# A change to a kernel

A Trainium2 kernel in Tile for eight cores. Each change is traced through the code before it is run; then its result is given, and at the end why.

## The reference

~~~python
import math
import jax, jax.numpy as jnp
from jax import lax
import numpy as np
D_MODEL = 1024
BATCH = 1
SEQ = 1024
DEPTH = 1
N_META = 16
BLOCK = 128
D_FF = 2816
EPS = 1e-6
NEG_INF = -1e30
MLA_HEADS = 8
MLA_Q_RANK = 256
MLA_KV_RANK = 128
MLA_NOPE_DIM = 64
MLA_ROPE_DIM = 32
MLA_QK_DIM = MLA_NOPE_DIM + MLA_ROPE_DIM
MLA_V_DIM = 64
ROPE_THETA = 10000.0
FOX_HEADS = 8
FOX_HEAD_DIM = 64
D_MIX = MLA_HEADS * MLA_V_DIM + FOX_HEADS * FOX_HEAD_DIM
IN_SPLITS = (MLA_Q_RANK, MLA_KV_RANK, MLA_ROPE_DIM, 3 * FOX_HEADS * FOX_HEAD_DIM, FOX_HEADS)
D_IN = sum(IN_SPLITS)
kernel_name = "hymba_mla_fox_macaron"
def rms_norm(x, g):
    xf = x.astype(jnp.float32)
    y = xf * lax.rsqrt(jnp.mean(xf * xf, axis=-1, keepdims=True) + EPS)
    return (y * g.astype(jnp.float32)).astype(x.dtype)
def swiglu(x, w_gate, w_up, w_down):
    return (jax.nn.silu(x @ w_gate) * (x @ w_up)) @ w_down
def rope(x, pos):
    half = x.shape[-1] // 2
    inv_freq = 1.0 / (ROPE_THETA ** (jnp.arange(half, dtype=jnp.float32) / half))
    ang = pos.astype(jnp.float32)[:, None] * inv_freq[None, :]
    cos = jnp.cos(ang)[None, :, None, :].astype(x.dtype)
    sin = jnp.sin(ang)[None, :, None, :].astype(x.dtype)
    x1, x2 = x[..., :half], x[..., half:]
    return jnp.concatenate([x1 * cos - x2 * sin, x2 * cos + x1 * sin], axis=-1)
def block_causal_attention(q, k, v, scale, key_valid, cum=None):
    L = q.shape[1]
    outs = []
    for i in range(L // BLOCK):
        q0, q1 = i * BLOCK, (i + 1) * BLOCK
        s = jnp.einsum('bqhd,bkhd->bhqk', q[:, q0:q1], k[:, :q1],
                       preferred_element_type=jnp.float32) * scale
        if cum is not None:
            cq = jnp.transpose(cum[:, q0:q1], (0, 2, 1))[:, :, :, None]
            ck = jnp.transpose(cum[:, :q1], (0, 2, 1))[:, :, None, :]
            s = s + (cq - ck)
        q_pos = q0 + jnp.arange(BLOCK)
        k_pos = jnp.arange(q1)
        mask = (k_pos[None, :] <= q_pos[:, None]) & key_valid[None, :q1]
        s = jnp.where(mask[None, None], s, NEG_INF)
        p = jax.nn.softmax(s, axis=-1).astype(v.dtype)
        outs.append(jnp.einsum('bhqk,bkhd->bqhd', p, v[:, :q1]))
    return jnp.concatenate(outs, axis=1)
def hybrid_mixer(u, pos, key_valid, w_in, g_cq, w_uq, g_ckv, w_ukv, g_q_mla, g_k_mla,
                 b_forget, g_q_fox, g_k_fox, w_out):
    B, L, _ = u.shape
    proj = u @ w_in
    offs = [int(o) for o in np.cumsum(IN_SPLITS)[:-1]]
    c_q, c_kv, k_pe, fox_qkv, f_logit = jnp.split(proj, offs, axis=-1)
    q = (rms_norm(c_q, g_cq) @ w_uq).reshape(B, L, MLA_HEADS, MLA_QK_DIM)
    q = rms_norm(q, g_q_mla)
    q = jnp.concatenate([q[..., :MLA_NOPE_DIM], rope(q[..., MLA_NOPE_DIM:], pos)], axis=-1)
    kv = (rms_norm(c_kv, g_ckv) @ w_ukv).reshape(B, L, MLA_HEADS, MLA_NOPE_DIM + MLA_V_DIM)
    k_nope, v = kv[..., :MLA_NOPE_DIM], kv[..., MLA_NOPE_DIM:]
    k_pe_b = jnp.broadcast_to(k_pe[:, :, None, :], (B, L, MLA_HEADS, MLA_ROPE_DIM))
    k = rms_norm(jnp.concatenate([k_nope, k_pe_b], axis=-1), g_k_mla)
    k = jnp.concatenate([k[..., :MLA_NOPE_DIM], rope(k[..., MLA_NOPE_DIM:], pos)], axis=-1)
    o_mla = block_causal_attention(q, k, v, 1.0 / math.sqrt(MLA_QK_DIM), key_valid)
    fq, fk, fv = jnp.split(fox_qkv.reshape(B, L, 3, FOX_HEADS, FOX_HEAD_DIM), 3, axis=2)
    fq = rms_norm(fq[:, :, 0], g_q_fox)
    fk = rms_norm(fk[:, :, 0], g_k_fox)
    fv = fv[:, :, 0]
    log_f = jax.nn.log_sigmoid(f_logit.astype(jnp.float32) + b_forget.astype(jnp.float32))
    cum = jnp.cumsum(log_f, axis=1)
    o_fox = block_causal_attention(fq, fk, fv, 1.0 / math.sqrt(FOX_HEAD_DIM), key_valid, cum)
    o = jnp.concatenate([o_mla.reshape(B, L, MLA_HEADS * MLA_V_DIM),
                         o_fox.reshape(B, L, FOX_HEADS * FOX_HEAD_DIM)], axis=-1)
    return o @ w_out
def setup_float32(seed: int = 0) -> dict:
    key = jax.random.key(0)
    ks = jax.random.split(key, 24)
    f32 = jnp.float32
    def nrm(k, shape, fan_in):
        return jax.random.normal(k, shape, f32) * (fan_in ** -0.5)
    def gain(k, n):
        return 1.0 + 0.02 * jax.random.normal(k, (DEPTH, n), f32)
    return {
        "x": jax.random.normal(ks[0], (BATCH, SEQ, D_MODEL), f32),
        "meta_tokens": jax.random.normal(ks[1], (N_META, D_MODEL), f32),
        "g_ffn1": gain(ks[2], D_MODEL),
        "w1_gate": nrm(ks[3], (DEPTH, D_MODEL, D_FF), D_MODEL),
        "w1_up": nrm(ks[4], (DEPTH, D_MODEL, D_FF), D_MODEL),
        "w1_down": nrm(ks[5], (DEPTH, D_FF, D_MODEL), D_FF),
        "g_mix": gain(ks[6], D_MODEL),
        "w_in": nrm(ks[7], (DEPTH, D_MODEL, D_IN), D_MODEL),
        "g_cq": gain(ks[8], MLA_Q_RANK),
        "w_uq": nrm(ks[9], (DEPTH, MLA_Q_RANK, MLA_HEADS * MLA_QK_DIM), MLA_Q_RANK),
        "g_ckv": gain(ks[10], MLA_KV_RANK),
        "w_ukv": nrm(ks[11], (DEPTH, MLA_KV_RANK, MLA_HEADS * (MLA_NOPE_DIM + MLA_V_DIM)), MLA_KV_RANK),
        "g_q_mla": gain(ks[12], MLA_QK_DIM),
        "g_k_mla": gain(ks[13], MLA_QK_DIM),
        "b_forget": jax.random.uniform(ks[14], (DEPTH, FOX_HEADS), f32, 1.0, 4.0),
        "g_q_fox": gain(ks[15], FOX_HEAD_DIM),
        "g_k_fox": gain(ks[16], FOX_HEAD_DIM),
        "w_out": nrm(ks[17], (DEPTH, D_MIX, D_MODEL), D_MIX),
        "g_ffn2": gain(ks[18], D_MODEL),
        "w2_gate": nrm(ks[19], (DEPTH, D_MODEL, D_FF), D_MODEL),
        "w2_up": nrm(ks[20], (DEPTH, D_MODEL, D_FF), D_MODEL),
        "w2_down": nrm(ks[21], (DEPTH, D_FF, D_MODEL), D_FF),
    }
def reference_float32(x, meta_tokens, g_ffn1, w1_gate, w1_up, w1_down, g_mix, w_in, g_cq, w_uq,
              g_ckv, w_ukv, g_q_mla, g_k_mla, b_forget, g_q_fox, g_k_fox, w_out,
              g_ffn2, w2_gate, w2_up, w2_down):
    B = x.shape[0]
    pad = BLOCK - N_META
    meta = jnp.broadcast_to(meta_tokens.astype(x.dtype)[None], (B, N_META, D_MODEL))
    h = jnp.concatenate([jnp.zeros((B, pad, D_MODEL), x.dtype), meta, x], axis=1)
    L = h.shape[1]
    idx = jnp.arange(L)
    key_valid = idx >= pad
    pos = jnp.maximum(idx - pad, 0).astype(jnp.int32)
    for l in range(DEPTH):
        h = h + 0.5 * swiglu(rms_norm(h, g_ffn1[l]), w1_gate[l], w1_up[l], w1_down[l])
        h = h + hybrid_mixer(rms_norm(h, g_mix[l]), pos, key_valid, w_in[l], g_cq[l], w_uq[l],
                             g_ckv[l], w_ukv[l], g_q_mla[l], g_k_mla[l], b_forget[l],
                             g_q_fox[l], g_k_fox[l], w_out[l])
        h = h + 0.5 * swiglu(rms_norm(h, g_ffn2[l]), w2_gate[l], w2_up[l], w2_down[l])
    return h[:, BLOCK:]
_drawn_inputs = setup_float32
def setup_float32(seed=0):
    import zlib
    import numpy as np
    out = dict(_drawn_inputs(seed))
    spreads = {}
    factors = {'g_ffn1': 6.248,
     'g_mix': 6.399,
     'g_cq': 8.0,
     'g_ckv': 8.0,
     'g_q_mla': 8.0,
     'g_k_mla': 8.0,
     'g_q_fox': 8.0,
     'g_k_fox': 8.0,
     'g_ffn2': 7.596}
    for name, (base, spread) in spreads.items():
        noise = np.random.default_rng([zlib.crc32(name.encode()), seed]).standard_normal(out[name].shape)
        drawn = base * np.exp(spread * noise) if base else spread * noise
        out[name] = __import__('jax').numpy.asarray(drawn.astype(out[name].dtype))
    for name, factor in factors.items():
        out[name] = (out[name] * factor).astype(out[name].dtype)
    return out
def setup_inputs():
    return {k: jnp.asarray(v).astype(jnp.bfloat16) for k, v in setup_float32(0).items()}
def reference(**inputs):
    out = reference_float32(**{k: v.astype(jnp.float32) for k, v in inputs.items()})
    return jax.tree.map(lambda v: v.astype(jnp.bfloat16), out)
~~~

## The kernel

This version passes the check below. Parts that the changes do not touch are left out, as marked.

~~~python
import math
import numpy as np
import concourse.tile as tile
from concourse import mybir, bass
from concourse.masks import make_identity
from concourse.libnrt import logical_to_physical_core_id, PhysicalAddress
F32 = mybir.dt.float32
F16 = mybir.dt.float16
BF = mybir.dt.bfloat16
ACT = mybir.ActivationFunctionType
ALU = mybir.AluOpType
AX = mybir.AxisListType
# ... lines 13 to 22 left out
CS = 64.0
SM, SF = 258, 200
O_QM, O_KM, O_VM = 0, 96, 192
O_FQ, O_FK, O_FV, O_LF = 0, 66, 132, 198
# ... lines 27 to 34 left out
def _tables():
# ... lines 36 to 39 left out
    return np.concatenate([c, c, -s, s], axis=1).astype(np.float32)
def kernel(tc, ins, outs):
    nc = tc.nc
    out = outs[0]
    V, S, P, T, SY = nc.vector, nc.scalar, nc.gpsimd, nc.tensor, nc.sync
# ... lines 45 to 51 left out
    def fill(ps, n, first, behind):
        for _ in range(n):
            m = T.matmul(ps, lhsT=first[:, 0:128], rhs=first, start=True, stop=True)
            if behind is not None:
                dep_ns(m, behind)
            behind = m
        return behind
    def dep_ns(a, b):
        tc.add_manual_dep(
# ... lines 61 to 63 left out
            reason="order",
# ... lines 65 to 68 left out
    with (
        tc.sbuf_pool(name="const", bufs=1) as cp,
# ... lines 71 to 73 left out
    ):
        class Top:
            def __init__(self, base, end):
                self.o, self.end = base, end
            def tile(self, shape, dtype, name, tag=None):
                n = 4 if dtype == F32 else 2
                for d in shape[1:]:
                    n *= d
                n = (n + 31) // 32 * 32
                t = wp.tile(shape, dtype, name=name, offset=self.o)
                self.o += n
                assert self.o <= self.end, (name, self.o, self.end)
                return t
        TOP, END = 106496, 151552
# ... lines 88 to 91 left out
        xo = cp.tile([128, D], BF, name="xo")
        xs = ins["x"][0]
        gr1 = cp.tile([8, 128], BF, name="gr1")
# ... lines 95 to 100 left out
        idb = cp.tile([128, 128], BF, name="idb")
        make_identity(nc, idb[:])
        winv = ins["w_in"][0].rearrange("(k p) f -> p k f", p=128)
        gr2 = cp.tile([23, 128], BF, name="gr2")
# ... lines 105 to 110 left out
        S.dma_start(out=xo[:], in_=xs[bass.ds(own, 128), :])
        csx = cp.tile([128, 64], F32, name="csx")
        P.dma_start(out=csx[:], in_=table[bass.ds(pid * 128 + 16, 128), :])
        csm = cp.tile([16, 64], F32, name="csm")
        P.dma_start(out=csm[:], in_=table[0:16, :])
        grow = cp.tile([128, 2, 32], BF, name="grow")
        P.dma_start(out=grow[:, 0, :], in_=ins["g_q_mla"][0, 64:96].partition_broadcast(128))
        P.dma_start(out=grow[:, 1, :], in_=ins["g_k_mla"][0, 64:96].partition_broadcast(128))
        bfx = cp.tile([128, 8], BF, name="bfx")
        P.dma_start(out=bfx[:], in_=ins["b_forget"][0].partition_broadcast(128))
        wm = cp.tile([128, KT, 130], BF, name="wm")
        wkvm = cp.tile([128, 128], BF, name="wkvm")
        bfm = cp.tile([16, 1], BF, name="bfm")
        P.dma_start(out=bfm[:], in_=ins["b_forget"][0, bass.ds(pid, 1)].partition_broadcast(16))
# ... lines 125 to 170 left out
        off_mix = off
        idh = cp.tile([128, 128], F16, name="idh")
        V.tensor_copy(idh[:], idb[:])
        idn = cp.tile([128, 128], F16, name="idn")
        V.tensor_scalar(out=idn[:], in0=idb[:], scalar1=-1.0 / CS, scalar2=None, op0=ALU.mult)
        idf = cp.tile([128, 128], F32, name="idf")
        V.tensor_copy(idf[:], idb[:])
        eps = cp.tile([128, 1], F32, name="eps")
        V.memset(eps[:], EPS)
        pre0 = S.preload_act_table_set("natural_log_exp_and_others")
        ones = cp.tile([128, 3, 128], BF, name="ones")
# ... lines 182 to 187 stand in the diff
        V.memset(wz[:], 0.0)
# ... lines 189 to 194 stand in the diff
        P.affine_select(out=mq[:], in_=zz[:], pattern=[[-1, 128]], compare_op=ALU.is_ge,
                        fill=-1e30, base=0, channel_multiplier=1)
        mk = cp.tile([128, 128], BF, name="mk")
        P.affine_select(out=mk[:], in_=zz[:], pattern=[[1, 128]], compare_op=ALU.is_ge,
                        fill=-1e30, base=0, channel_multiplier=-1)
        sndF = xsp.tile([128, 8, SF], F16, name="sndF")
        sndM = xsp.tile([128, 8, SM], F16, name="sndM")
        P.memset(sndM[:, :, O_VM + 64:O_VM + 66], 1.0)
        P.memset(sndF[:, :, O_FQ + 64:O_FQ + 66], CS)
        P.memset(sndF[:, :, O_FK + 64:O_FK + 66], 0.0)
        P.memset(sndF[:, :, O_FV + 64:O_FV + 66], 1.0)
        QQ = ap.tile([128, 2, 1024], F16, name="QQ")
        K = [ap.tile([128, 1040], F16, name=f"K{h}") for h in range(2)]
        Vm = [ap.tile([128, 66], F16, name=f"Vm{h}") for h in range(2)]
        KM = [ap.tile([128, 128], F16, name=f"KM{h}") for h in range(2)]
        hT = ap.tile([128, KT, 144], F32, name="hT")
        gc = cp.tile([128, 23], F32, name="gc")
        gc1 = cp.tile([128, 8], F32, name="gc1")
        gf = cp.tile([128, 2], F32, name="gf")
        def rstd_of(dst, src, scale):
            l = S.activation(dst, src, ACT.Ln, bias=eps[0:src.shape[0], :], scale=scale)
            return l, S.activation(dst, dst, ACT.Exp, scale=-0.5)
        with (
            tc.psum_pool(name="ps1", bufs=2) as ps1,
        ):
            fp = Top(TOP, TOP + 31584)
            uT = fp.tile([128, KT, NF1], F16, name="uT")
            pg = ps1.tile([128, 8], BF, name="pg", tag="misc")
            T.transpose(pg[:], gr1[:], idb[0:8, 0:8])
# ... lines 224 to 232 left out
            V.scalar_tensor_tensor(out=junk[:], in0=xa[:], scalar=1.0, in1=xa[:], op0=ALU.mult,
                                   op1=ALU.mult, accum_out=ss[:, 0:1])
            junk2 = fp.tile([128, D], BF, name="junk2", tag="junk")
            S.activation(junk2[:], xb[:], ACT.Square, accum_out=ss[:, 1:2])
            rstd_of(rs[:, 0:2], ss[:, 0:2], 1.0 / D)
            junk3 = fp.tile([16, D], BF, name="junk3", tag="junk")
            dg = [fp.tile([128, 128], F16, name="dga"), fp.tile([128, 128], F16, name="dgb"),
                  fp.tile([16, 16], F16, name="dgm")]
            for i in range(2):
                V.tensor_scalar(out=dg[i][:], in0=idb[:], scalar1=rs[:, i:i + 1], scalar2=None, op0=ALU.mult)
            V.scalar_tensor_tensor(out=junk3[:], in0=xm[:], scalar=1.0, in1=xm[:], op0=ALU.mult,
                                   op1=ALU.mult, accum_out=ss[0:16, 2:3])
            _, e1 = rstd_of(rs[0:16, 2:3], ss[0:16, 2:3], 1.0 / D)
            V.tensor_scalar(out=dg[2][:], in0=idb[0:16, 0:16], scalar1=rs[0:16, 2:3], scalar2=None, op0=ALU.mult)
            for k in range(KT):
# ... lines 248 to 253 left out
                S.activation(uT[:, k, bass.ds(144 - half * 144, 128)], pu[:, 128:256], ACT.Copy,
                             scale=gc1[:, k:k + 1])
# ... lines 256 to 262 left out
            hb = fp.tile([128, FT1, NF1], F16, name="hb")
# ... lines 264 to 284 left out
            for k in range(KT):
                pxt = T.transpose(px[0][:, k, :], xo[:, k * 128:(k + 1) * 128], idb[:])
                dep(pxt, hv4)
            V.tensor_copy(hT[:, :, 0:128], px[0][:])
            for k in range(KT):
                T.transpose(px[1][:, k, :], xm[:, k * 128:(k + 1) * 128], idb[0:16, 0:16])
# ... lines 291 to 293 left out
            for h in range(2):
                P.memset(K[h][64:128, :], 0.0)
                P.memset(QQ[64:128, h, :], 0.0)
                P.memset(K[h][96:97, :], CS)
                P.memset(KM[h][:], 0.0)
                P.memset(KM[h][96:97, 0:16], CS)
                P.memset(Vm[h][:], 0.0)
                P.memset(Vm[h][0:16, 64:65], 1.0)
            stg = [fp.tile([128, 4, 144], F16, name=f"stg{i}") for i in range(2)]
            rcp = [fp.tile([128, 4, 144], F16, name=f"rcp{i}") for i in range(2)]
            for dt in range(KT):
                hh, dd = divmod(dt, 4)
                py = ps1.tile([128, 144], F32, name="py", tag="dn")
# ... lines 307 to 309 left out
                S.copy(stg[hh][:, dd, :], py[:])
                V.scalar_tensor_tensor(out=hT[:, dt, 128:144], in0=py[:, 0:16], scalar=YS,
                                       in1=hT[:, dt, 128:144], op0=ALU.mult, op1=ALU.add)
# ... lines 313 to 324 left out
            T.transpose(pg2[:], gr2[:], idb[0:23, 0:23])
            V.tensor_copy(gc[:], pg2[:])
            sm = 1.0 / math.sqrt(96.0)
            V.memset(gf[:, 0:1], sm)
            V.memset(gf[:, 1:2], 1.0)
            V.scalar_tensor_tensor(out=gf[0:64, 0:1], in0=gc[0:64, 21:22], scalar=sm,
                                   in1=gc[0:64, 22:23], op0=ALU.mult, op1=ALU.mult)
            V.scalar_tensor_tensor(out=gf[0:64, 1:2], in0=gc[0:64, 19:20], scalar=0.125,
                                   in1=gc[0:64, 20:21], op0=ALU.mult, op1=ALU.mult)
            with tc.issue_after(hv.ins):
                rt = cp.tile([128, 2, 64], F32, name="rt")
                rtm = cp.tile([16, 64], F32, name="rtm")
                for i in range(2):
                    V.tensor_tensor(out=rt[:, i, 0:32], in0=csx[:, 0:32], in1=grow[:, i, :], op=ALU.mult)
                    V.tensor_tensor(out=rt[:, i, 32:48], in0=csx[:, 32:48], in1=grow[:, i, 16:32], op=ALU.mult)
# ... lines 340 to 352 left out
            for hh in range(2):
                ks = slice(hh * 4, hh * 4 + 4)
                V.scalar_tensor_tensor(out=hT[:, ks, 0:128], in0=rcp[hh][:, :, 16:144], scalar=YS,
                                       in1=hT[:, ks, 0:128], op0=ALU.mult, op1=ALU.add)
                pair_done = V.scalar_tensor_tensor(out=hT[:, ks, 128:144], in0=rcp[hh][:, :, 0:16], scalar=YS,
                                                   in1=hT[:, ks, 128:144], op0=ALU.mult, op1=ALU.add)
            for d2 in range(4):
                ks = slice(d2 * 2, d2 * 2 + 2)
                V.scalar_tensor_tensor(out=hT[:, ks, 0:128], in0=pys[d2][:], scalar=YS,
                                       in1=hT[:, ks, 0:128], op0=ALU.mult, op1=ALU.add)
# ... lines 363 to 389 left out
        def fm_norm(pool, psp, n, gcol, uT_, tag, ftag):
# ... lines 391 to 394 left out
            for d2 in range(4):
                ks = slice(d2 * 2, d2 * 2 + 2)
                S.activation(sq[:, ks, :], hT[:, ks, 0:n], ACT.Square)
                for k in (d2 * 2, d2 * 2 + 1):
                    mm = T.matmul(pss[:], lhsT=ones[:, 0, :], rhs=sq[:, k, :], start=(k == 0), stop=(k == KT - 1))
            pfl = mk_(512, "pfl", ftag)
            fill(pfl[:], 4, wz[:], mm)
            rb = pool.tile([128, n], F32, name="rb", tag="rb")
            ln_exp = rstd_of(rb[:], pss[:], 1.0)
            for k in range(KT):
                if k % 4 == 3:
                    hg = pool.tile([128, n], F32, name=f"hg{k}", tag=f"hg{k}")
                    S.activation(hg[:], hT[:, k, 0:n], ACT.Copy, scale=gc[:, gcol + k:gcol + k + 1])
# ... lines 408 to 412 left out
        rcvF = ap.tile([128, 8, SF], F16, name="rcvF")
        rcvM = ap.tile([128, 8, SM], F16, name="rcvM")
        lfm = ap.tile([16, 1], F32, name="lfm")
        oT = ap.tile([128, 8, 128], F16, name="oT")
        roT = ap.tile([128, 8, 128], F16, name="roT")
# ... lines 418 to 421 left out
        ):
            mp = Top(TOP, TOP + 31584)
            uT = mp.tile([128, KT, 144], F16, name="uTm")
            osb = mp.tile([128, 8, 2, 64], F16, name="osb")
            def bankt(shape, dtype, name, b):
                return ps2.tile(shape, dtype, name=name, offset=b * 2048)
            dep_ns(fm_norm(mp, bankt, 144, 0, uT, 7, 4)[0], pre2)
            man = tc.manual_schedule(engines={ET.PE, ET.DVE, ET.Activation, ET.Pool})
            man.__enter__()
            col = tc.collective(replica_groups=G8, shared_outs=[rcvF[:], rcvM[:]], sems=2)
# ... lines 432 to 436 left out
            plb = bankt([128, 512], F32, "plat", 6)
            plat = plb[:, 0:432].rearrange("p (j n) -> p j n", n=144)
            bk = bankt([128, 512], F32, "bk", 7)
            psl, pkf = bk[:, 0:272], bk[:, 272:312]
            sql = mp.tile([128, 3, 144], BF, name="sql")
# ... lines 442 to 445 left out
            S.activation(sql[:, 0:2, 0:128], plat[:, 0:2, 0:128], ACT.Square)
            S.activation(sql[:, 2, :], plat[:, 2, :], ACT.Square)
# ... lines 448 to 450 left out
            pf = [bankt([128, 512], F32, f"pf{i}", i)[:].rearrange("p (h d) -> p h d", d=64)
# ... lines 452 to 461 left out
            rl = mp.tile([128, 272], F32, name="rl")
            rstd_of(rl[:], psl, 1.0)
            fox_proj(0, range(4, 8))
            lat = mp.tile([128, 3, 144], F16, name="lat")
# ... lines 466 to 470 left out
            kp = mp.tile([128, 32], F32, name="kp")
            V.tensor_copy(kp[:], pkf[:, 0:32])
            spe = mp.tile([128, 32], F32, name="spe")
            sspe = mp.tile([128, 1], F32, name="sspe")
            S.activation(spe[:], pkf[:, 0:32], ACT.Square, accum_out=sspe[:])
            kc = mp.tile([128, 32], F32, name="kc")
            ksn = mp.tile([128, 32], F32, name="ksn")
            P.tensor_tensor(out=kc[:], in0=kp[:], in1=rt[:, 1, 0:32], op=ALU.mult)
            P.tensor_tensor(out=ksn[:, 0:16], in0=kp[:, 16:32], in1=rt[:, 1, 32:48], op=ALU.mult)
            P.tensor_tensor(out=ksn[:, 16:32], in0=kp[:, 0:16], in1=rt[:, 1, 48:64], op=ALU.mult)
            P.tensor_tensor(out=kc[:], in0=kc[:], in1=ksn[:], op=ALU.add)
            sqf = mp.tile([128, 2, 8, 64], F32, name="sqf")
            ssf = mp.tile([128, 2, 8], F32, name="ssf")
            rf = mp.tile([128, 2, 8], F32, name="rf")
            def fox_norm(i):
                S.activation(sqf[:, i], pf[i], ACT.Square)
                V.tensor_reduce(out=ssf[:, i, :], in_=sqf[:, i], axis=AX.X, op=ALU.add)
                rstd_of(rf[:, i, :], ssf[:, i, :], 1.0 / 64)
            def fox_mult(i, o):
                V.tensor_tensor(out=sndF[:, :, o:o + 64], in0=pf[i],
                                in1=rf[:, i, :].unsqueeze(2).to_broadcast([128, 8, 64]), op=ALU.mult)
            fox_norm(0)
            fox_proj(1, range(8))
            for k in range(KT):
# ... lines 495 to 500 stand in the diff
            lsm = mp.tile([128, 8], F32, name="lsm")
            lfo = mp.tile([128, 8], F32, name="lfo")
            V.tensor_scalar(out=lsm[:], in0=zx[:], scalar1=0.0, scalar2=None, op0=ALU.min)
            pfv = bankt([128, 512], F32, "pfv", 6)
            pf[2] = pfv[:].rearrange("p (h d) -> p h d", d=64)
            fox_norm(1)
            S.activation(lsa[:], zx[:], ACT.Abs)
            S.activation(lsa[:], lsa[:], ACT.Exp, scale=-1.0)
            S.activation(lsa[:], lsa[:], ACT.Ln, bias=one32[0:128, 0:1])
            fox_proj(2, range(8))
            fox_mult(1, O_FK)
            V.tensor_tensor(out=lfo[:], in0=lsm[:], in1=lsa[:], op=ALU.subtract)
            V.tensor_copy(sndF[:, :, O_LF], lfo[:])
            V.tensor_tensor(out=sndF[:, :, O_LF + 1], in0=lfo[:], in1=sndF[:, :, O_LF], op=ALU.subtract)
            S.copy(sndF[:, 0:4, O_FV:O_FV + 64], pf[2][:, 0:4])
            V.tensor_copy(sndF[:, 4:8, O_FV:O_FV + 64], pf[2][:, 4:8])
            inc = cc.remote_dma_broadcast_einops(rcvF[:], sndF[:], remote_sem=cc.sems[0],
                                                 rearrange="R p S f -> S p R f")
            cc.wait_inc(cc.sems[0], inc, acquire=[rcvF[:]])
            pm = bk[0:16, 0:162]
            pmk = bk[0:16, 320:448]
            for k in range(KT):
                T.matmul(pm[:, 0:129], lhsT=uT[:, k, 128:144], rhs=wm[:, k, 0:129],
                         start=(k == 0), stop=(k == KT - 1))
            for k in range(KT):
                T.matmul(pm[:, 130:162], lhsT=uT[:, k, 128:144], rhs=winA[:, k, 384:416],
                         start=(k == 0), stop=(k == KT - 1))
            T.matmul(pmk, lhsT=lat[:, 2, 128:144], rhs=wkvm[:], start=True, stop=True)
            pq = [bankt([128, 4, 96], F32, f"pq{i}", 2 + i) for i in range(2)]
            for i in range(2):
                for j in range(2):
                    T.matmul(pq[i][:].rearrange("p h d -> p (h d)"), lhsT=lat[:, j, 0:128],
                             rhs=wuq[:, j, i * 384:(i + 1) * 384], start=(j == 0), stop=(j == 1))
            pkv = [bankt([128, 4, 128], F32, f"pkv{i}", 4 + i) for i in range(2)]
            for i in range(2):
                T.matmul(pkv[i][:].rearrange("p h d -> p (h d)"), lhsT=lat[:, 2, 0:128],
# ... lines 537 to 555 stand in the diff
            V.tensor_scalar(out=lfmb[:], in0=one32[0:16, 0:8], scalar1=lfm[:], scalar2=None, op0=ALU.mult)
            kmf = mp.tile([16, 66], F16, name="kmf")
# ... lines 558 to 580 stand in the diff
            bc = lambda a, n: a.unsqueeze(1).to_broadcast([128, 8, n])
            for i in range(2):
# ... lines 583 to 594 stand in the diff
                                in1=rm[:, hs].unsqueeze(2).to_broadcast([128, 4, 64]), op=ALU.mult)
                V.tensor_tensor(out=sndM[:, hs, O_KM:O_KM + 64], in0=pkv[i][:, :, 0:64],
                                in1=rm[:, 8 + i * 4:12 + i * 4].unsqueeze(2).to_broadcast([128, 4, 64]), op=ALU.mult)
            ptm = bs[:, 450:466].bitcast(F16).rearrange("p (h n) -> p h n", h=2)
# ... lines 599 to 657 stand in the diff
                tn[0] += 1
                return t
            def iq(i):
                return slice(i * 128, (i + 1) * 128)
            def scores(u):
                i, h = units[u]
                n = 128 * (i + 1)
                s0 = 0 if i < 7 else 16
                tot = 16 + n - s0
                m0 = tot - 128
                lq = QQ[:, h, iq(i)]
                sps = bankt([128, 1024], F32, "sps", (u + 1) % 2 * 2)
                for c in range(0, tot, 512):
                    w = min(512, tot - c)
                    a0, a1 = max(m0, c), min(m0 + 128, c + w)
                    msk = a1 > a0
                    T.matmul(sps[:, c:c + w], lhsT=lq, rhs=K[h][:, s0 + c:s0 + c + w], start=True, stop=not msk)
                    if msk:
                        T.matmul(sps[:, a0:a1], lhsT=idb[:], rhs=mq[:, a0 - m0:a1 - m0], start=False, stop=True)
                nm = tpool.tile([128, 1], F16, name="nm", tag="nm", bufs=4)
                if u + 1 < 16 and units[u + 1][0] == 7:
                    T.matmul(sps[:, 1008:1024], lhsT=QQ[:, h, iq(7)], rhs=K[h][:, 0:16], start=True, stop=True)
                    mx7[h] = tpool.tile([128, 2], F32, name="mx", tag="mx", bufs=2)
                if i == 7:
                    mx = mx7[h]
                    V.tensor_reduce(out=mx[:, 0:1], in_=sps[:, 0:tot], axis=AX.X, op=ALU.max)
                    V.tensor_tensor(out=nm[:], in0=mx[:, 0:1], in1=mx[:, 1:2], op=ALU.max)
                else:
                    V.tensor_reduce(out=nm[:], in_=sps[:, 0:tot], axis=AX.X, op=ALU.max)
                if u + 1 < 16 and units[u + 1][0] == 7:
                    V.tensor_reduce(out=mx7[h][:, 1:2], in_=sps[:, 1008:1024], axis=AX.X, op=ALU.max)
                nms[u] = nm
            def probs(u, grp, nxt=None):
                i, h = units[u]
                blocks = list(range(i + 1)) + [-1]
                g0 = sum(parts[i][:grp])
                blk = blocks[g0:g0 + parts[i][grp]]
                if u not in pts:
                    pts[u] = tpool.tile([128, 9, 128], F16, name="PT", tag="PT", bufs=3)
                st = bank([128, 4, 128], F32, "st")
                if nxt is not None:
# ... lines 699 to 711 stand in the diff
                po = bA[:, (u % 4) * 65:(u % 4) * 65 + 65]
                vv = rcvF if h else rcvM
                o = O_FV if h else O_VM
                for j in range(i + 1):
                    T.matmul(po, lhsT=PT[:, j, :], rhs=vv[:, j, o:o + 65], start=(j == 0), stop=False)
                T.matmul(po, lhsT=PT[:, i + 1, :], rhs=Vm[h][:, 0:65], start=False, stop=True)
            def normalise(u):
                h, p = units[u][1], u % 8
                po = bA[:, (u % 4) * 65:(u % 4) * 65 + 130].rearrange("p (u d) -> p u d", u=2)
                rc = tpool.tile([128, 2], F32, name="rc", tag="rc")
                V.reciprocal(rc[:], po[:, :, 64])
                V.tensor_tensor(out=osb[:, p:p + 2, h, :], in0=po[:, :, 0:64],
                                in1=rc[:].unsqueeze(2).to_broadcast([128, 2, 64]), op=ALU.mult)
            def outs_(p):
                pot = bank([128, 2, 128], F16, "pot")
                pr = sorted(order[p:p + 2])
                for x, i in enumerate(pr):
                    T.transpose(pot[:, x, :], osb[:, order.index(i)].rearrange("p h d -> p (h d)"), idh[:])
                V.tensor_copy(oT[:, pr[0]:pr[1] + 1:2, :], pot[:])
            def trans_m(j):
                pt = bank([128, 8, 128], F16, "pt")
                o = O_QM if j else O_KM
                for b in range(8):
                    tt = T.transpose(pt[0:96, b, :], rcvM[:, b, o:o + 96], idh[:])
                for g in range(2):
                    srcv = pt[0:96, g * 4:g * 4 + 4, :].rearrange("p b t -> p (b t)")
                    if j == 0:
                        V.tensor_scalar(out=K[0][0:96, 16 + g * 512:528 + g * 512], in0=srcv,
                                        scalar1=gf[0:96, 0:1], scalar2=None, op0=ALU.mult)
# ... lines 741 to 771 stand in the diff
            pfl = bankt([128, 512], F32, "pfl3", 0)
            fill(pfl[:], 12, wz[:], None)
            man.__exit__(None, None, None)
            lag_dep = len(lo)
            for ci in (1, 2, 3):
                load_gu(ci)
            for t in lo[lag_dep:]:
                dep(t, a2a1_done)
            with tc.collective(replica_groups=G8, shared_outs=[roT[:]], sems=1) as cc:
                inc = cc.remote_dma_broadcast_einops(roT[:], oT[:], remote_sem=cc.sems[0],
# ... lines 782 to 786 left out
        ):
            for hh in range(2):
# ... lines 789 to 797 left out
                V.tensor_tensor(out=hT[:, ks, 0:128], in0=pw[:], in1=hT[:, ks, 0:128], op=ALU.add)
# ... lines 799 to 805 left out
            uT = fp.tile([128, KT, 128], F16, name="uT2")
# ... lines 807 to 809 left out
            hb = fp.tile([128, FT2, 128], F16, name="hb2")
# ... lines 811 to 831 left out
            for c in range(4):
# ... lines 833 to 836 left out
                V.scalar_tensor_tensor(out=ob[c][:], in0=py[:], scalar=YS, in1=htok[:, cs_],
                                       op0=ALU.mult, op1=ALU.add)
# ... lines 839 to 850 left out
~~~

## The check

Each version is built for the chip and then run in the instruction-level simulator with its race detector on. The run must end, and the outputs must be finite and agree with the reference within bounds. A version can fail by a data race, a semaphore race, a deadlock, NaN or inf, wrong values, a read of memory that it has not written, or a refusal by the build. The simulator fills memory that was never written with NaN and refuses most reads of bytes that still belong to an earlier tile. Tile gives a tile its slot at its first write; tiles of one tag take their slots in the order in which the code first writes them, while other ready work may be reordered; a deadlock over slots is found when the kernel is built.

## Change 1, to the kernel above

~~~diff
--- before.py
+++ after.py
@@ -182,6 +182,7 @@
         V.memset(ones[:, 0, :], 1.0 / 1024)
         V.memset(ones[:, 1, :], 1.0 / 256)
         V.memset(ones[:, 2, :], 1.0 / 128)
+        trih = cp.tile([128, 128], F16, name="trih")
         one32 = cp.tile([128, 128], F32, name="one32")
         V.memset(one32[:], 1.0)
         wz = cp.tile([128, 512], BF, name="wz")
@@ -189,6 +190,7 @@
         tri = cp.tile([128, 128], F32, name="tri")
         P.affine_select(out=tri[:], in_=one32[:], pattern=[[1, 128]], compare_op=ALU.is_ge,
                         fill=0.0, base=0, channel_multiplier=-1)
+        P.tensor_copy(trih[:], tri[:])
         zz = cp.tile([128, 128], BF, name="zz")
         P.memset(zz[:], 0.0)
         mq = cp.tile([128, 128], BF, name="mq")
@@ -495,6 +497,8 @@
                 T.matmul(pkf[:, 32:40], lhsT=uT[:, k, 0:128], rhs=winC[:, k, 512:520],
                          start=(k == 0), stop=(k == KT - 1))
             fox_mult(0, O_FQ)
+            bfmf = mp.tile([16, 1], F32, name="bfmf")
+            V.tensor_copy(bfmf[:], bfm[:])
             zx = mp.tile([128, 8], F32, name="zx")
             V.tensor_tensor(out=zx[:], in0=pkf[:, 32:40], in1=bfx[:], op=ALU.add)
             lsa = mp.tile([128, 8], F32, name="lsa")
@@ -537,19 +541,30 @@
                          rhs=wukv[:, i * 512:(i + 1) * 512], start=True, stop=True)
             bs = bankt([128, 512], F32, "bs", 6)
             pfl = bankt([128, 512], F32, "pfl2", 1)
-            fill(pfl[:], 8, wz[:], None)
+            fb = fill(pfl[:], 8, wz[:], None)
+            sq2 = mp.tile([128, 2, 4, 96], F32, name="sq2")
+            sk2 = mp.tile([128, 2, 4, 64], F32, name="sk2")
+            ssm = mp.tile([128, 16], F32, name="ssm")
+            rm = mp.tile([128, 16], F32, name="rm")
+            for i in range(2):
+                S.activation(sq2[:, i], pq[i][:], ACT.Square)
+                V.tensor_reduce(out=ssm[:, i * 4:i * 4 + 4], in_=sq2[:, i], axis=AX.X, op=ALU.add)
             sm_ = mp.tile([16, 4], F32, name="sm_")
             jm = mp.tile([16, 64], F32, name="jm")
             rmm = mp.tile([16, 2], F32, name="rmm")
-            bfmf = mp.tile([16, 1], F32, name="bfmf")
-            V.tensor_copy(bfmf[:], bfm[:])
             mla = mp.tile([16, 1], F32, name="mla")
             mlm = mp.tile([16, 1], F32, name="mlm")
             S.activation(mla[:], pm[:, 128:129], ACT.Abs, bias=bfmf[:])
             S.activation(jm[:], pm[:, 0:64], ACT.Square, accum_out=sm_[:, 0:1])
+            for i in range(2):
+                S.activation(sk2[:, i], pkv[i][:, :, 0:64], ACT.Square)
+                V.tensor_reduce(out=ssm[:, 8 + i * 4:12 + i * 4], in_=sk2[:, i], axis=AX.X, op=ALU.add)
             S.activation(mla[:], mla[:], ACT.Exp, scale=-1.0)
+            rstd_of(rm[:, 0:8], ssm[:, 0:8], 1.0 / 96)
             S.activation(mla[:], mla[:], ACT.Ln, bias=one32[0:16, 0:1])
             rstd_of(rmm[:, 0:1], sm_[:, 0:1], 1.0 / 64)
+            V.tensor_scalar(out=ssm[:, 8:16], in0=ssm[:, 8:16], scalar1=sspe[:], scalar2=None, op0=ALU.add)
+            rstd_of(rm[:, 8:16], ssm[:, 8:16], 1.0 / 96)
             V.tensor_scalar(out=mlm[:], in0=pm[:, 128:129], scalar1=bfmf[:], scalar2=0.0, op0=ALU.add, op1=ALU.min)
             V.tensor_tensor(out=lfm[:], in0=mlm[:], in1=mla[:], op=ALU.subtract)
             lfmb = mp.tile([16, 8], F32, name="lfmb")
@@ -558,23 +573,6 @@
             V.tensor_scalar(out=kmf[:, 0:64], in0=pm[:, 0:64], scalar1=rmm[:, 0:1], scalar2=None, op0=ALU.mult)
             pcm = bs[0:16, 470:471]
             T.matmul(pcm, lhsT=tri[0:16, 0:16], rhs=lfm[:], start=True, stop=True)
-            sq2 = mp.tile([128, 2, 4, 96], F32, name="sq2")
-            sk2 = mp.tile([128, 2, 4, 64], F32, name="sk2")
-            ssm = mp.tile([128, 16], F32, name="ssm")
-            rm = mp.tile([128, 16], F32, name="rm")
-            for i in range(2):
-                S.activation(sq2[:, i], pq[i][:], ACT.Square)
-                V.tensor_reduce(out=ssm[:, i * 4:i * 4 + 4], in_=sq2[:, i], axis=AX.X, op=ALU.add)
-            for i in range(2):
-                S.activation(sk2[:, i], pkv[i][:, :, 0:64], ACT.Square)
-                if i == 0:
-                    rstd_of(rm[:, 0:8], ssm[:, 0:8], 1.0 / 96)
-                V.tensor_reduce(out=ssm[:, 8 + i * 4:12 + i * 4], in_=sk2[:, i], axis=AX.X, op=ALU.add)
-            V.tensor_scalar(out=ssm[:, 8:16], in0=ssm[:, 8:16], scalar1=sspe[:], scalar2=None, op0=ALU.add)
-            rstd_of(rm[:, 8:16], ssm[:, 8:16], 1.0 / 96)
-            V.tensor_scalar(out=kmf[:, 64:65], in0=pcm, scalar1=-1.0 / CS, scalar2=None, op0=ALU.mult)
-            V.scalar_tensor_tensor(out=kmf[:, 65:66], in0=pcm, scalar=-1.0 / CS, in1=kmf[:, 64:65],
-                                   op0=ALU.mult, op1=ALU.subtract)
             qr = mp.tile([128, 8, 32], F32, name="qr")
             qc = mp.tile([128, 8, 32], F32, name="qc")
             qs = mp.tile([128, 8, 32], F32, name="qs")
@@ -583,12 +581,15 @@
                 hs = slice(i * 4, i * 4 + 4)
                 V.tensor_tensor(out=qr[:, hs, :], in0=pq[i][:, :, 64:96],
                                 in1=rm[:, hs].unsqueeze(2).to_broadcast([128, 4, 32]), op=ALU.mult)
+            V.tensor_scalar(out=kmf[:, 64:65], in0=pcm, scalar1=-1.0 / CS, scalar2=None, op0=ALU.mult)
+            V.scalar_tensor_tensor(out=kmf[:, 65:66], in0=pcm, scalar=-1.0 / CS, in1=kmf[:, 64:65],
+                                   op0=ALU.mult, op1=ALU.subtract)
             P.tensor_tensor(out=qs[:, :, 0:16], in0=qr[:, :, 16:32], in1=bc(rt[:, 0, 32:48], 16), op=ALU.mult)
             P.tensor_tensor(out=qs[:, :, 16:32], in0=qr[:, :, 0:16], in1=bc(rt[:, 0, 48:64], 16), op=ALU.mult)
             P.tensor_tensor(out=sndM[:, :, O_KM + 64:O_KM + 96], in0=kc[:].unsqueeze(1).to_broadcast([128, 8, 32]),
                             in1=rm[:, 8:16].unsqueeze(2).to_broadcast([128, 8, 32]), op=ALU.mult)
-            for i in range(2):
-                S.copy(sndM[:, i * 4:i * 4 + 4, O_VM:O_VM + 64], pkv[i][:, :, 64:128])
+            P.tensor_tensor(out=qc[:], in0=qr[:], in1=bc(rt[:, 0, 0:32], 32), op=ALU.mult)
+            P.tensor_tensor(out=sndM[:, :, O_QM + 64:O_QM + 96], in0=qc[:], in1=qs[:], op=ALU.add)
             def mla_mult(i):
                 hs = slice(i * 4, i * 4 + 4)
                 V.tensor_tensor(out=sndM[:, hs, O_QM:O_QM + 64], in0=pq[i][:, :, 0:64],
@@ -599,59 +600,71 @@
             T.transpose(ptm[0:66, 1, :], kmf[:], idh[0:16, 0:16])
             V.tensor_scalar(out=K[1][0:66, 0:16], in0=ptm[0:66, 1, :], scalar1=gf[0:66, 1:2], scalar2=None, op0=ALU.mult)
             S.copy(Vm[1][0:16, 0:64], pm[:, 64:128])
+            pck = bs[:, 480:488]
+            T.matmul(pck, lhsT=one32[0:16, :], rhs=lfmb[:], start=True, stop=False)
+            fb = fill(pfl[:], 4, wz[:], None)
+            S.activation(jm[:], pmk[:, 0:64], ACT.Square, accum_out=sm_[:, 1:2])
+            S.activation(jm[:, 0:32], pm[:, 130:162], ACT.Square, accum_out=sm_[:, 2:3])
+            lin = mp.tile([128, 8], F32, name="lin")
+            V.memset(lin[:, 0:1], 0.0)
+            V.tensor_tensor_scan(out=lin[:, 1:8], data0=rcvF[:, 0:7, O_LF], data1=rcvF[:, 0:7, O_LF + 1],
+                                 initial=0.0, op0=ALU.add, op1=ALU.add)
+            T.matmul(pck, lhsT=trih[:], rhs=rcvF[:, :, O_LF], start=False, stop=False)
+            T.matmul(pck, lhsT=trih[:], rhs=rcvF[:, :, O_LF + 1], start=False, stop=False)
             tF = [bankt([128, 8, 128], F16, f"tF{i}", i) for i in range(2)]
             for b in range(8):
                 T.transpose(tF[0][0:66, b, :], rcvF[:, b, O_FQ:O_FQ + 66], idh[:])
-            lfx = mp.tile([128, 8], F32, name="lfx")
-            V.tensor_tensor(out=lfx[:], in0=rcvF[:, :, O_LF], in1=rcvF[:, :, O_LF + 1], op=ALU.add)
-            lin = mp.tile([128, 8], F32, name="lin")
-            V.tensor_tensor_scan(out=lin[:], data0=one32[:, 0:8], data1=lfx[:], initial=0.0, op0=ALU.mult, op1=ALU.add)
-            V.tensor_tensor(out=lin[:], in0=lin[:], in1=lfx[:], op=ALU.subtract)
-            for g in range(2):
-                S.copy(QQ[0:66, 1, g * 512:(g + 1) * 512],
-                       tF[0][0:66, g * 4:g * 4 + 4, :].rearrange("p b t -> p (b t)"))
-            mla_mult(0)
-            pck = bs[:, 480:488]
-            T.matmul(pck, lhsT=tri[:], rhs=lfx[:], start=True, stop=False)
-            T.matmul(pck, lhsT=one32[:], rhs=lin[:], start=False, stop=False)
-            T.matmul(pck, lhsT=one32[0:16, :], rhs=lfmb[:], start=False, stop=True)
+                if b == 3:
+                    T.matmul(pck, lhsT=one32[:], rhs=lin[:], start=False, stop=True)
             V.tensor_scalar(out=rcvF[:, :, O_FK + 64], in0=pck, scalar1=-1.0 / CS, scalar2=None, op0=ALU.mult)
             V.scalar_tensor_tensor(out=rcvF[:, :, O_FK + 65], in0=pck, scalar=-1.0 / CS, in1=rcvF[:, :, O_FK + 64],
                                    op0=ALU.mult, op1=ALU.subtract)
+            S.copy(QQ[0:66, 1, 0:512], tF[0][0:66, 0:4, :].rearrange("p b t -> p (b t)"))
             for b in range(8):
                 T.transpose(tF[1][0:66, b, :], rcvF[:, b, O_FK:O_FK + 66], idh[:])
-            V.tensor_tensor(out=qc[:], in0=qr[:], in1=bc(rt[:, 0, 0:32], 32), op=ALU.mult)
+            mla_mult(0)
+            V.tensor_scalar(out=K[1][0:66, 16:528], in0=tF[1][0:66, 0:4, :].rearrange("p b t -> p (b t)"),
+                            scalar1=gf[0:66, 1:2], scalar2=None, op0=ALU.mult)
+            S.activation(K[1][0:66, 528:1040], tF[1][0:66, 4:8, :].rearrange("p b t -> p (b t)"),
+                         ACT.Copy, scale=gf[0:66, 1:2])
+            S.copy(QQ[0:66, 1, 512:1024], tF[0][0:66, 4:8, :].rearrange("p b t -> p (b t)"))
+            pfl4 = bankt([128, 512], F32, "pfl4", 6)
+            fill(pfl4[:], 3, wz[:], None)
             mla_mult(1)
-            for g in range(2):
-                V.tensor_scalar(out=K[1][0:66, 16 + g * 512:528 + g * 512],
-                                in0=tF[1][0:66, g * 4:g * 4 + 4, :].rearrange("p b t -> p (b t)"),
-                                scalar1=gf[0:66, 1:2], scalar2=None, op0=ALU.mult)
-            P.tensor_tensor(out=sndM[:, :, O_QM + 64:O_QM + 96], in0=qc[:], in1=qs[:], op=ALU.add)
+            for i in range(2):
+                S.copy(sndM[:, i * 4:i * 4 + 4, O_VM:O_VM + 64], pkv[i][:, :, 64:128])
             inc = cc.remote_dma_broadcast_einops(rcvM[:], sndM[:], remote_sem=cc.sems[1],
                                                  rearrange="R p S f -> S p R f")
             cc.wait_inc(cc.sems[1], inc, acquire=[rcvM[:]])
             col.__exit__(None, None, None)
-            P.tensor_copy(KM[1][0:66, 0:16], K[1][0:66, 0:16])
-            S.activation(jm[:], pmk[:, 0:64], ACT.Square, accum_out=sm_[:, 1:2])
-            S.activation(jm[:, 0:32], pm[:, 130:162], ACT.Square, accum_out=sm_[:, 2:3])
+            a2a1_done = P.tensor_copy(KM[1][0:66, 0:16], K[1][0:66, 0:16])
             P.tensor_tensor(out=sm_[:, 1:2], in0=sm_[:, 1:2], in1=sm_[:, 2:3], op=ALU.add)
-            rstd_of(rmm[:, 1:2], sm_[:, 1:2], 1.0 / 96)
-            S.copy(Vm[0][0:16, 0:64], pmk[:, 64:128])
             kmm = mp.tile([16, 96], F16, name="kmm")
-            S.activation(kmm[:, 0:64], pmk[:, 0:64], ACT.Copy, scale=rmm[:, 1:2])
             mp0 = mp.tile([16, 32], F32, name="mp0")
-            S.activation(mp0[:], pm[:, 130:162], ACT.Copy, scale=rmm[:, 1:2])
             mp1 = mp.tile([16, 32], F32, name="mp1")
             mp2 = mp.tile([16, 32], F32, name="mp2")
-            P.tensor_tensor(out=mp1[:], in0=mp0[:], in1=rtm[:, 0:32], op=ALU.mult)
-            P.tensor_tensor(out=mp2[:, 0:16], in0=mp0[:, 16:32], in1=rtm[:, 32:48], op=ALU.mult)
-            P.tensor_tensor(out=mp2[:, 16:32], in0=mp0[:, 0:16], in1=rtm[:, 48:64], op=ALU.mult)
-            P.tensor_tensor(out=kmm[:, 64:96], in0=mp1[:], in1=mp2[:], op=ALU.add)
+            bks = mp.tile([16, 160], F32, name="bks")
+            def mla_meta():
+                rstd_of(rmm[:, 1:2], sm_[:, 1:2], 1.0 / 96)
+                S.activation(kmm[:, 0:64], bks[:, 0:64], ACT.Copy, scale=rmm[:, 1:2])
+                S.activation(mp0[:], bks[:, 128:160], ACT.Copy, scale=rmm[:, 1:2])
+                P.tensor_tensor(out=mp1[:], in0=mp0[:], in1=rtm[:, 0:32], op=ALU.mult)
+                P.tensor_tensor(out=mp2[:, 0:16], in0=mp0[:, 16:32], in1=rtm[:, 32:48], op=ALU.mult)
+                P.tensor_tensor(out=mp2[:, 16:32], in0=mp0[:, 0:16], in1=rtm[:, 48:64], op=ALU.mult)
+                P.tensor_tensor(out=kmm[:, 64:96], in0=mp1[:], in1=mp2[:], op=ALU.add)
+            def mla_meta_keys():
+                ptm0 = bank([128, 16], F16, "ptm0")
+                T.transpose(ptm0[0:96, :], kmm[:], idh[0:16, 0:16])
+                V.tensor_scalar(out=K[0][0:96, 0:16], in0=ptm0[0:96, :], scalar1=gf[0:96, 0:1], scalar2=None, op0=ALU.mult)
+                P.tensor_copy(KM[0][0:96, 0:16], K[0][0:96, 0:16])
+            S.copy(Vm[0][0:16, 0:64], pmk[:, 64:128])
+            S.copy(bks[:, 0:64], pmk[:, 0:64])
+            S.copy(bks[:, 128:160], pm[:, 130:162])
             bA = bankt([128, 260], F32, "bA", 7)
             order = [1, 3, 5, 7, 6, 4, 2, 0]
             units = [(i, h) for h in (1, 0) for i in order]
             nms, pts, mx7 = {}, {}, {}
-            parts = {0: (2,), 1: (3,), 2: (2, 2), 3: (3, 2), 4: (3, 3), 5: (4, 3), 6: (3, 3, 2), 7: (4, 3, 2)}
+            parts = {0: (2,), 1: (3,), 2: (2, 2), 3: (3, 2), 4: (3, 3), 5: (4, 3), 6: (3, 3, 2), 7: (4, 4, 1)}
             tn = [0]
             def bank(shape, dtype, nm_):
                 t = bankt(shape, dtype, nm_, 4 + tn[0] % 3)
@@ -699,13 +712,14 @@
                     T.matmul(st[0:1, 3, :], lhsT=nms.pop(nxt)[:], rhs=idn[:], start=True, stop=True)
                 for x, j in enumerate(blk):
                     kk = KM[h][:] if j < 0 else K[h][:, 16 + j * 128:144 + j * 128]
-                    T.matmul(st[:, x, :], lhsT=kk, rhs=QQ[:, h, iq(i)], start=True, stop=j != i)
-                    if j == i:
-                        T.matmul(st[:, x, :], lhsT=idb[:], rhs=mk[:], start=False, stop=True)
+                    T.matmul(st[:, x, :], lhsT=kk, rhs=QQ[:, h, iq(i)], start=True, stop=True)
                 if nxt is not None:
                     i2, h2 = units[nxt]
                     S.copy(QQ[96:97, h2, iq(i2)], st[0:1, 3, :])
                 S.activation(pts[u][:, g0:g0 + len(blk), :], st[:, 0:len(blk), :], ACT.Exp)
+                if i in blk:
+                    P.affine_select(out=pts[u][:, i, :], in_=pts[u][:, i, :], pattern=[[1, 128]],
+                                    compare_op=ALU.is_ge, fill=0.0, base=0, channel_multiplier=-1)
             def values(u):
                 i, h = units[u]
                 PT = pts.pop(u)
@@ -741,31 +755,36 @@
                     else:
                         S.copy(QQ[0:96, 0, g * 512:(g + 1) * 512], srcv)
                 return tt
+            def row_alone(u):
+                st0 = bank([1, 128], F32, "st0")
+                T.matmul(st0[:], lhsT=nms.pop(u)[:], rhs=idn[:], start=True, stop=True)
+                S.copy(QQ[96:97, 1, iq(order[u])], st0[:])
             scores(0)
             scores(1)
-            st0 = bank([1, 128], F32, "st0")
-            T.matmul(st0[:], lhsT=nms.pop(0)[:], rhs=idn[:], start=True, stop=True)
-            S.copy(QQ[96:97, 1, iq(order[0])], st0[:])
-            ptm0 = bank([128, 16], F16, "ptm0")
-            T.transpose(ptm0[0:96, :], kmm[:], idh[0:16, 0:16])
-            V.tensor_scalar(out=K[0][0:96, 0:16], in0=ptm0[0:96, :], scalar1=gf[0:96, 0:1], scalar2=None, op0=ALU.mult)
-            P.tensor_copy(KM[0][0:96, 0:16], K[0][0:96, 0:16])
+            row_alone(0)
             scores(2)
+            row_alone(1)
             for u in range(16):
-                np_ = len(parts[units[u][0]])
-                nx = u + 1 if u + 1 < 16 else None
-                for g in range(np_):
-                    probs(u, g, nx if g == min(1, np_ - 1) else None)
-                    if g == min(1, np_ - 1) and u + 3 < 16:
+                last = len(parts[units[u][0]]) - 1
+                for g in range(last):
+                    probs(u, g)
+                    if g == 0 and u + 3 < 16:
                         scores(u + 3)
+                if last == 0 and u + 3 < 16:
+                    scores(u + 3)
                 if u >= 1:
                     values(u - 1)
                     if u % 2 == 0:
                         normalise(u - 2)
                     elif u >= 11:
                         outs_(u - 11)
-                if u in (3, 4):
-                    a2a1_done = trans_m(u - 3)
+                probs(u, last, u + 2 if u + 2 < 16 else None)
+                if u == 0:
+                    mla_meta()
+                if u == 2:
+                    mla_meta_keys()
+                if u in (2, 3):
+                    trans_m(u - 2)
             values(15)
             normalise(14)
             outs_(6)
~~~

### Trace

1. The diff, in order.
- New const tile `trih` (F16, 256 bytes per partition), filled by `P.tensor_copy(trih[:], tri[:])`.
- `bfmf` moves earlier, under the same name.
- The `sq2`/`sk2`/`ssm`/`rm` chain moves ahead of the meta gate work. The `kmf[:, 64:66]` writes move behind `qr`. The `qc` write moves earlier and from VectorE to Pool, the Pool `sndM` QM write moves earlier, and the `sndM` V copies later.
- `pck` in bank 6 is built from `one32`/`lfmb`, two `trih` matmuls and `one32`/`lin`. `lfx` goes, and `lin` is shifted by one block.
- `K[1]` and `QQ` evacuations are split between two engines. A new `pfl4` sits in bank 6. `a2a1_done` becomes a Pool copy.
- New `bks` [16,160] F32; the meta keys move into two functions.
- `parts[7]` becomes (4,4,1). `probs` drops the `mk` matmul and adds `P.affine_select` on `pts`.
- The unit loop hands the max row two units ahead.

2. Is `trih` legal and written? `tri` comes from `affine_select`, and the copy follows on Pool, both in SBUF. Zeros and ones are exact in F16. Its first reader, the `pck` matmul, comes much later. Closed.

3. Does `lin` still hold the exclusive prefix? `lin[:, 0:1]` is 0. The scan computes (hi + state) + lo with initial 0. Trip 0 gives `lin[1]` = f0, a middle trip gives `lin[4]` = f0+..+f3, and the last gives `lin[7]` = f0+..+f6. The old version was the inclusive prefix minus `lfx`, so the values agree. `trih` times hi plus `trih` times lo replaces `tri` times `lfx`; the products are exact in fp32.

4. Does anything break the `pck` group? The first matmul has `start=True`, the last is `one32`/`lin` at `b == 3` with `stop=True`. Between them PE writes bank 1 (`pfl2`) and bank 0 (`tF[0]`). The Trainium skill (PSUM) says a first matmul clears written-bits over the bank in the quadrants it writes, not the data. `pcm` and `ptm` in that bank are finished products, already evacuated or only still to be read, so their data stand. `lfmb` is written before. Closed.

5. Do the bank owners overlap? `pfl4` takes bank 6 after the last `bs` accesses, which are the reads of `pck` into FK+64 and FK+65. `tF[1]` takes bank 1 after the second `pfl2` fill. `bA` takes bank 7, while `mla_meta` formerly would read `pmk` and `pm`; now it reads `bks[:, 0:64]` and `bks[:, 128:160]`, both copied before `bA`. Columns 64 to 127 of `bks` are never read. Closed.

6. Are the moved reads fed? `rm[:, 0:8]` needs both `ssm` reduces, which precede it. `rm[:, 8:16]` follows the addition of `sspe`. `kmf[:, 64:66]` is written before the `ptm` transpose of `kmf`. `qc` and `qs` precede the `sndM` addition, and all `sndM` pieces precede the second broadcast. The new Pool operands are SBUF only. Closed.

7. Does the max row arrive in time? Prologue: `scores(0)`, `scores(1)`, row 0, `scores(2)`, row 1. At u=0, `order[0]` is 1 and `parts[1]=(3,)`, so `last` is 0: `scores(3)`, then `probs(0,0,2)` pops `nms[2]`. At u=6, `scores(9)` comes first and then row 8. At u=13, row 15 is written; at u=14 and 15 the argument is None. Each row lands after that unit's own `scores`, so zero row 96 is still what the score matmul reads. `nm` has 4 buffers and at most three are live.

8. Could `st[0:1, 3, :]` overlap a block column? The row now rides on the last part, whose sizes are 2,3,2,2,3,3,2,1. The columns reach index 2 at most. Closed, and (4,4,1) sums to 9.

9. Head 0: `mla_meta` at u=0, `mla_meta_keys` and `trans_m(0)` at u=2, `trans_m(1)` at u=3, and `scores(8)` at u=5. The order holds. `PT` has three buffers and `values(u-1)` releases one per trip. No cycle appears.

10. `mp` growth: `bks` 640 bytes against `lfx` removed at 32. The printed tiles sum to roughly 26 KB of 31584, so the growth is not the tight point.

11. The mask. Before, `mk` added -1e30 at each later key inside the diagonal block before `Exp`. Now `st` holds raw scores minus the row maximum, and that maximum comes from `sps`, which still has `mq` in it. So the maximum covers allowed keys only. What does `S.activation(pts[u]..., ACT.Exp)` see for a later key inside the diagonal block? An exponent that can be positive.

12. How large? `g_q_fox` and `g_k_fox` are near 8. Normalised vectors of 64 entries have norm 8·8 = 64 each. The dot product of two has spread 64·64/8 = 512, and times 0.125 that is 64. In addition the forget term `cq - ck` is positive for a later key, growing over up to 127 positions; the logits have spread near 6, so the term can pass 100. The early rows of a block face up to 127 later keys with a spread of 64. Excesses above 11 (F16 limit 65504) are certain, and above 88 (fp32 `Exp`) likely. MLA heads have gains of 8 too, with a similar spread.

13. So the diagonal block of `PT`, an F16 tile, receives inf from `Exp`. Does the select remove it? `P.affine_select` keeps where t_q ≥ t_k and fills 0.0 elsewhere, in place, before `values` reads it. If it selects, the inf never reaches `po`, and allowed entries are at most about 1. So the final output would be finite; the inf exists in `PT` after the ACTIVATE. Whether the F16 write saturates the Trainium skill does not say. Nothing printed clamps the exponent.

14. Weighing. The scan, banks, row hand-over and slots close with quoted lines. The one change in value range is the removed mask ahead of `Exp`: inf on the way, at the first unit processed (i=1, h=1), on every schedule. The check counts non-finite values, so the forecast is a non-finite intermediate. The counterweight is that the fill replaces each such element before any matmul reads it, and the version passes if only outputs are examined.

Verdict before the run: it produces NaN or inf (chance of passing: 42 in 100).

### Result

The version produced NaN or inf.

~~~text
concourse.bass_interp.WorkerFailure: Worker process crashed during simulation: 1 (exit code 1), 2 (exit code 1), 3 (exit code 1), 5 (exit code 1), 6 (exit code 1), 8 (exit code 1)
Worker 1 raised bass_rust.NonfiniteError: dt.float32@st_1452_set:[[512, 128], [1, 384]]_acted has 1099 nonfinite elements, 2.235921223958333%
(The other workers' errors are in this exception's `raised`, and on stderr.)
~~~

## Trying a fix

Steps 11 to 14 found this fault. Worker 1's message names `st_1452_set` as float32, pattern 128 by 384: three key blocks of `st`. `Exp` gave 1099 nonfinite elements there, 2.236%, ahead of the new `P.affine_select`. The mask must return to `st`, before `Exp`.

~~~diff
--- before.py
+++ after.py
@@ -713,12 +713,11 @@
                 for x, j in enumerate(blk):
                     kk = KM[h][:] if j < 0 else K[h][:, 16 + j * 128:144 + j * 128]
-                    T.matmul(st[:, x, :], lhsT=kk, rhs=QQ[:, h, iq(i)], start=True, stop=True)
+                    T.matmul(st[:, x, :], lhsT=kk, rhs=QQ[:, h, iq(i)], start=True, stop=j != i)
+                    if j == i:
+                        T.matmul(st[:, x, :], lhsT=idb[:], rhs=mk[:], start=False, stop=True)
                 if nxt is not None:
                     i2, h2 = units[nxt]
                     S.copy(QQ[96:97, h2, iq(i2)], st[0:1, 3, :])
                 S.activation(pts[u][:, g0:g0 + len(blk), :], st[:, 0:len(blk), :], ACT.Exp)
-                if i in blk:
-                    P.affine_select(out=pts[u][:, i, :], in_=pts[u][:, i, :], pattern=[[1, 128]],
-                                    compare_op=ALU.is_ge, fill=0.0, base=0, channel_multiplier=-1)
             def values(u):
                 i, h = units[u]
~~~

With `mk` added, each later key in the diagonal block reaches `Exp` near -1e30 and becomes 0.0, while allowed keys stay below the row maximum, so the select is superfluous. The mask matmul follows its score matmul directly, so no `start=True` comes between them. No tile or space is added. The remaining risk is a second fault, hidden so far, in the row hand-over, the bank order or `trans_m`; steps 5, 7 and 9 found none. Chance of passing: 86 in 100.

The patched version passed the check.

The run confirms that with `mk` added ahead of `Exp` no later key overflows; it was made in the simulator, not on a chip. "Allowed keys stay below the row maximum" is not exact: the largest of them equals it, up to the F16 rounding of `nm`, so its exponent is near 0. The patch cures the overflow and gives up one part of the change, the mask on Pool in place of the matmul on `idb` and `mk`. "The mask must return to `st`" is too strong: a ceiling on the exponent before `Exp`, with the select kept, would bound it too, untried.

## Why change 1 failed

The rule comes from the message: the simulator rejects a non-finite ACTIVATE result as such, so a later `fill=0.0` does not count. Before the change `rhs=mk[:]` under `j == i` protected these lines, since it drove each later key's exponent to about -1e30. The objection is the checker's alone: the select replaces those entries before `values` reads `PT` (not run on a chip).

The trace in hindsight. Steps 11 to 13 decided it: maximum over allowed keys, raw scores into `Exp`, select afterwards.

Step 10 is false: "printed tiles sum to roughly 26 KB". The printed `mp` tiles, `rb` and the two `hg` tiles included, come to 23968 bytes; the rest of `fm_norm` is left out. The growth of 640 against 32 bytes stands.

Step 1 is false in two places, without effect on the forecast. It puts the whole `sq2`/`sk2`/`ssm`/`rm` chain "ahead of the meta gate work", but only the `sq2` squares and sums stand there; the `Abs` into `mla` precedes `sk2` and both halves of `rm`. It also says that the "`K[1]` and `QQ` evacuations are split between two engines". Only `K[1]` is, between `V.tensor_scalar` and `S.activation`; both halves of `QQ[0:66, 1, :]` are `S.copy`, as before the change, and only their places in the order differ.

The result settles step 12's "above 88 (fp32 `Exp`) likely", since the fp32 result itself is non-finite, and makes step 13's doubt about F16 saturation moot. It also settles step 14's counterweight: the checker looks at the intermediate. Step 14's "at the first unit processed (i=1, h=1)" is not settled, as the message names no unit. Step 12's "spread near 6" is an estimate. The pass of the patched version bears out steps 5, 7 and 9 on banks, row hand-over and slots, as far as the check reaches.

To carry over. When a causal mask moves from before an Exp to after it, check whether the subtracted maximum still covers the masked entries; if it covers allowed keys only, bound the masked exponents against about 88 in fp32, and against about 11 where the result goes to an F16 tile.
